# A change to a kernel

A Trainium2 kernel in raw Bass. Each change is traced through the code before it is run; then its result is given, and at the end why.

## The inputs

From the reference program:

~~~python
D_MODEL = 1024
BATCH = 1
SEQ = 1024
DEPTH = 2
CHUNK = 64
SSD_HEADS = 16
SSD_HEAD_DIM = 64
SSD_INNER = SSD_HEADS * SSD_HEAD_DIM
SSD_GROUPS = 2
SSD_STATE = 128
SSD_CONV = 4
SSD_CHUNK = CHUNK
SSD_CONV_DIM = SSD_INNER + 2 * SSD_GROUPS * SSD_STATE
SGU_BLOCK = 128
SGU_GROUPS = 8
SGU_WIDTH = 1024
SGU_GROUP_DIM = SGU_WIDTH // SGU_GROUPS
EVEN_IN = SSD_INNER + SSD_CONV_DIM + SSD_HEADS + 2 * SGU_WIDTH
EVEN_MIX = SSD_INNER + SGU_WIDTH
DIFF_HEADS = 8
DIFF_HEAD_DIM = 64
DIFF_V_DIM = 2 * DIFF_HEAD_DIM
DIFF_QK = DIFF_HEADS * 2 * DIFF_HEAD_DIM
Q_BLOCK = 128
D_FF = 4 * D_MODEL
DEEPNORM_ALPHA = (2 * DEPTH) ** 0.25
DEEPNORM_BETA = (8 * DEPTH) ** -0.25
N_EVEN = (DEPTH + 1) // 2
N_ODD = DEPTH // 2
LN_EPS = 1e-5
kernel_name = 'hybrid_ssd_sgu_diffattn_deepnorm'
~~~

The reference program's inputs, by name, type and shape:

~~~text
x: float32 [1, 1024, 1024]
even_w_in: float32 [1, 1024, 4624]
even_conv_w: float32 [1, 4, 1536]
even_conv_b: float32 [1, 1536]
even_dt_bias: float32 [1, 16]
even_a_log: float32 [1, 16]
even_d: float32 [1, 16]
even_ssd_norm_w: float32 [1, 1024]
even_sgu_ln_g: float32 [1, 1024]
even_sgu_ln_b: float32 [1, 1024]
even_sgu_w: float32 [1, 8, 128, 128]
even_sgu_b: float32 [1, 8, 128]
even_w_out: float32 [1, 2048, 1024]
odd_w_qkv: float32 [1, 1024, 3072]
odd_lambda_q1: float32 [1, 64]
odd_lambda_k1: float32 [1, 64]
odd_lambda_q2: float32 [1, 64]
odd_lambda_k2: float32 [1, 64]
odd_subln_w: float32 [1, 128]
odd_w_out: float32 [1, 1024, 1024]
ln_mix_g: float32 [2, 1024]
ln_mix_b: float32 [2, 1024]
ln_ffn_g: float32 [2, 1024]
ln_ffn_b: float32 [2, 1024]
mlp_w_up: float32 [2, 1024, 4096]
mlp_w_down: float32 [2, 4096, 1024]
~~~

## The kernel

This version passes the check below. Parts that the changes do not touch are left out, as marked.

~~~python
import math
from contextlib import ExitStack, contextmanager
import concourse.bass as bass
from concourse import mybir
F32 = mybir.dt.float32
F32R = mybir.dt.float32r
ALU = mybir.AluOpType
ACT = mybir.ActivationFunctionType
P = 128
D = 1024
SEQ = 1024
KT = D // P
TT = SEQ // P
HALF = 512
F_FF = 4 * D
HEADS = 16
HPT = 2
GROUPS = 2
TPG = KT // GROUPS
CONV = 4
CHUNK = 64
QK = D
SGU_G = 8
DIFF_H = 8
ALPHA = 4.0 ** 0.25
EPS = 1e-5
LAMBDA_INIT = 0.8 - 0.6 * math.exp(-0.3)
SCALE = 64 ** -0.5
NEG = -1e30
SHARED = 46400 // 4 + TT * D
COL_Z, COL_X = 0, D
COL_B = 2 * D
COL_C = COL_B + GROUPS * P
COL_DT = COL_C + GROUPS * P
COL_U = COL_DT + HEADS
COL_V = COL_U + D
N_DT, N_SSD = 0, 1
SSD_TILES = 2 + 2 * TPG
N_SGU = N_SSD + GROUPS * SSD_TILES
N_MLP0 = N_SGU + SGU_G
N_ATT = N_MLP0 + F_FF // P
N_MLP1 = N_ATT + 3 * DIFF_H
N_END = N_MLP1 + F_FF // P
Q_SSD = 0
Q_V = Q_SSD + KT
Q_SGU = Q_V + KT
Q_MLP0 = Q_SGU + SGU_G
Q_ATT = Q_MLP0 + F_FF // P
Q_MLP1 = Q_ATT + DIFF_H
Q_END = Q_MLP1 + F_FF // P
D_SSD = 0
D_SGU = D_SSD + KT // 2
D_MLP0 = D_SGU + SGU_G // 2
D_MLP1 = D_MLP0 + F_FF // P // 2
D_END = D_MLP1 + F_FF // P // 2
H_SGU = KT
H_MLP0 = H_SGU + SGU_G
H_MLP1 = H_MLP0 + F_FF // P
ROW_CW, ROW_CB, ROW_NW, ROW_SUB = 0, CONV * 12, CONV * 12 + 12, CONV * 12 + 20
ROWS = ROW_SUB + 1
SMALL = 11
DA, ACS, DT, DECAY, CHUNKDECAY = range(5)
ORDER = [7, 0, 6, 1, 5, 2, 4, 3]
BLOCKS = TT + 1
GROUP = ((0, 1, 6, 7), (2, 3, 4, 5))
UP_AT = {0: (0, 0), 1: (0, 1), 2: (1, 0), 3: (1, 1), 5: (2, 0), 7: (2, 1)}
SPLIT_AT = {1: 1, 3: 2, 5: 3}
UNITS = [(s, b) for gr in GROUP for s in gr for b in range(2)]
UNITS_AT = {0: (0, 0), 1: (0, 3), 2: (3, 6), 3: (6, 8), 4: (8, 10), 5: (10, 12), 6: (12, 14), 7: (14, 16)}
class Chain:
    def __init__(self, eng, sem):
        self.eng, self.sem, self.k, self.off = eng, sem, 0, 0
    def __call__(self, ins):
        ins.then_inc(self.sem, 1)
        self.k += 1
        self.eng.wait_ge(self.sem, self.off + self.k)
    @contextmanager
    def loop(self, times, steps):
        with self.eng.Fori(0, times) as i:
            off, k = self.off, self.k
            if steps:
                self.off = self.off + i * steps
            yield i
            assert self.k - k == steps, (self.k - k, steps)
            self.off, self.k = off, k + steps * times
class Index:
    def __init__(self, at, off=0, half=0):
        self.at, self.off, self.half = at, off, half
    def __add__(self, k):
        return Index(self.at + k, self.off, self.half)
    def count(self, k, per=1):
        return self.off * per + (self.at * per + k)
    @property
    def slot(self):
        return self.at % 2
    def filled(self):
        return self.half * 16 + 16 * (self.at // 2 + 1)
def build(nc, t, out):
    with ExitStack() as ctx:
        program(nc, ctx, t, out)
def program(nc, ctx, t, out):
    def sb(name, shape, dt=F32, at=None):
        return (at or ctx).enter_context(nc.sbuf_tensor(name, shape, dt))
    def sem(name):
        return ctx.enter_context(nc.semaphore(name))
    act_hi = sb("act_hi", [P, KT, SEQ], F32R)
    act_lo = sb("act_lo", [P, KT, SEQ], F32R)
    at = ExitStack()
    ysq_sum = sb("ysq_sum", [P, GROUPS, SEQ], at=at)
    ysq_new = sb("ysq_new", [P, SEQ], at=at)
    at.close()
    hid_hi = sb("hid_hi", [P, 2, SEQ], F32R)
    hid_lo = sb("hid_lo", [P, 2, SEQ], F32R)
    wu_raw = sb("wu_raw", [P, 2, KT, P])
    wu_hi = sb("wu_hi", [P, 2, KT, P], F32R)
# ... lines 116 to 130 left out
    ostat = sb("ostat", [P, 3, TT])
    def share(*tensors, at=None):
        at = at or ctx
        return [sb(name, shape, dt, at) for name, shape, dt in tensors]
    at = ExitStack()
    big, = share(("big", [P, TT, D], F32), at=at)
    ssd_at = ExitStack()
    upper, negmask, par, parj, parf = share(
        ("upper", [P, P], F32),
        ("negmask", [P, P], F32),
        ("par", [P, TT, 5, HEADS], F32), ("parj", [P, TT, 5, HPT], F32), ("parf", [P, 8], F32), at=ssd_at)
    tmp_at = ExitStack()
    rows, d_rows, d_rep, dtT, dtb, sp, a_row, lrow = share(
        ("rows", [ROWS, P], F32), ("d_rows", [KT, 2], F32), ("d_rep", [KT, P], F32), ("dtT", [HEADS, SEQ], F32),
        ("dtb", [HEADS, 1], F32), ("sp", [P, 6, P], F32), ("a_row", [P, HEADS], F32), ("lrow", [P, 4, 64], F32),
        at=tmp_at)
    tmp_at.close()
    cT, b_tok, cb, cin, xsT, x_dt, x_dec, c_dec, mt, state = share(
        ("cT", [P, SEQ], F32), ("b_tok", [P, TT, P], F32), ("cb", [P, SEQ], F32), ("cin", [P, CONV - 1 + SEQ], F32),
        ("xsT", [P, SEQ], F32), ("x_dt", [P, TT, P], F32), ("x_dec", [P, TT, P], F32), ("c_dec", [P, SEQ], F32),
        ("mt", [P, SEQ], F32), ("state", [P, TT, P], F32), at=tmp_at)
    tmp_at.close()
    ssd_at.close()
    vgam, vbet = share(("vgam", [P, D], F32), ("vbet", [P, D], F32), at=tmp_at)
    tmp_at.close()
    u_t, v_g, ws, wsT, bs = share(("u_t", [P, SEQ], F32), ("v_g", [P, TT, P], F32), ("ws", [P, P], F32),
                                  ("wsT", [P, P], F32), ("bs", [P, P], F32), at=tmp_at)
    tmp_at.close()
    at.close()
    relu_h, sq_h, gam, bet = share(("relu_h", [P, 2, HALF], F32), ("sq_h", [P, 2, HALF], F32),
                                   ("gam", [P, D], F32), ("bet", [P, D], F32), at=at)
    at.close()
    q_hi, q_lo, k_hi, k_lo, v_hi, v_lo, pt_hi, pt_lo = share(
        *[(f"{x}_{y}", [P, SEQ], F32R) for x in "qk" for y in ("hi", "lo")],
        *[(f"{x}_{y}", [P, TT, P], F32R) for x in ("v", "pt") for y in ("hi", "lo")], at=at)
    tab, e01 = share(("tab", [P, SEQ], F32), ("e01", [P, 2, BLOCKS * P], F32), at=at)
    at.close()
    sb("shared", [P, SHARED - TT * D])
    acc = sb("acc", [P, TT, D])
    qs = ((q_hi, q_lo), (hid_hi[:, 1, :], hid_lo[:, 1, :]))
    ks = ((k_hi, k_lo), (wd_hi[:, 1, :], wd_lo[:, 1, :]))
    vT = wd_raw[:, 1, :]
    osq = wd_raw[:, 1, 0:HALF]
    up_ps = [ctx.enter_context(nc.psum_tensor(f"up_ps{i}", [P, SEQ], F32)) for i in range(2)]
    dn_ps = [ctx.enter_context(nc.psum_tensor(f"dn_ps{i}", [P, SEQ], F32)) for i in range(2)]
# ... lines 176 to 198 left out
    ln_std = sem("ln_std")
    ln_done = sem("ln_done")
    dve_step = sem("dve_step")
    act_step = sem("act_step")
# ... lines 203 to 242 left out
    vg_ready = sem("vg_ready")
# ... lines 244 to 278 left out
    def halves(x):
        return x.rearrange("p (b n) -> p b n", b=2)
    def eight(ps):
        return ps[:, :].rearrange("p (k n) -> p k n", k=KT)
    def mlp_load(eng, load, l, n0):
        with eng.Fori(0, F_FF // P // 2) as i:
            for u in range(2):
                load(Index(n0 + u, i * 2, i), t["mlp_w_up"][l], (i * 2 + u) * P)
    def mlp_strips(eng, strip, l, q0):
        with eng.Fori(0, F_FF // P // 2) as i:
            for u in range(2):
                strip(Index(q0 + u, i * 2, i), t["mlp_w_down"][l], i * 2 * P + u * P)
    def ln_load(eng, number, gname, bname, l):
        eng.wait_ge(ln_done, TT * number)
        eng.dma_start(gam[:, :], t[gname][l].partition_broadcast(P)).then_inc(ln_in, 16)
        eng.dma_start(bet[:, :], t[bname][l].partition_broadcast(P)).then_inc(ln_in, 16)
    def ln_order(number):
        return [s for gr in GROUP for s in gr] if number == 3 else list(range(TT))
    def wait_piece(eng, p):
        if p % 4 == 3:
            eng.wait_ge(v_done, TT * (p // 4 + 1))
        else:
            eng.wait_ge(v_piece, p // 4 * 3 + p % 4 + 1)
    def ebuf(s):
        w = (s + 1) * P
        return slice(0, w) if s >= 4 else slice(BLOCKS * P - w, BLOCKS * P)
    def four(ps):
        return ps.rearrange("p (k n) -> p k n", k=4)
    def hid_group(hid, gr):
        pairs = hid[:, 0, :].rearrange("p (a n) -> p a n", n=2 * P)
        return pairs[:, 0:4:3, :] if gr == 0 else pairs[:, 1:3, :]
    def group_ps(ps, gr):
        return ps.rearrange("p (a n) -> p a n", n=2 * P)
    block = ctx.enter_context(nc.Block())
    @block.sync
    def _(sp_):
        def load(n, w, col):
            if n.at >= 2:
                sp_.wait_ge(wu_split, n.count(-1))
            sp_.dma_start(wu_raw[:, n.slot], w.rearrange("(k p) n -> p k n", p=P)[:, :, bass.ds(col, P)]
                          ).then_inc(wu_in[n.slot], 16)
        for i in range(4):
            sp_.dma_start(big[:, 2 * i:2 * i + 2, :], x_tok[:, 2 * i:2 * i + 2, :]).then_inc(x_in[i], 16)
        load(Index(N_DT), w_in, COL_DT)
        for g in range(GROUPS):
# ... lines 324 to 338 left out
        for s in range(TT):
            sp_.wait_ge(ln_done, TT * 4 + s + 1)
            sp_.dma_start(out_tok[:, s, :], acc[:, s, :]).then_inc(out_sent, 16)
        sp_.wait_ge(out_sent, 16 * TT)
    @block.gpsimd
    def _(pool):
        def strip(q, w, row):
            if q.at >= 2:
                pool.wait_ge(wd_split, q.count(-1))
            pool.dma_start(wd_raw[:, q.slot], w[bass.ds(row, P), :]).then_inc(wd_in[q.slot], 16)
        small = [
            (rows[ROW_CW:ROW_CB], t["even_conv_w"][0].rearrange("k (t p) -> (k t) p", p=P)),
# ... lines 351 to 359 left out
        for dst, src in small:
            pool.dma_start(dst, src).then_inc(small_in, 16)
        nc.gpsimd.memset(ident[:, :], 0.0).then_inc(consts, 1)
        nc.gpsimd.memset(upper[:, :], 1.0).then_inc(consts, 1)
        nc.gpsimd.memset(negmask[:, :], 0.0).then_inc(consts, 1)
        nc.gpsimd.memset(ones[:, :], 1.0).then_inc(consts, 1)
        pool.wait_ge(consts, 4)
        nc.gpsimd.affine_select(out=ident[:, :], in_=ident[:, :], compare_op=ALU.not_equal, fill=1.0, base=0,
                                pattern=[[-1, P]], channel_multiplier=1).then_inc(consts, 1)
        for m, fill in ((upper, 0.0), (negmask, NEG)):
            nc.gpsimd.affine_select(out=m[:, :], in_=m[:, :], compare_op=ALU.is_ge, fill=fill, base=0,
                                    pattern=[[1, P]], channel_multiplier=-1).then_inc(consts, 1)
        for j in range(2):
            strip(Index(Q_SSD + j), w_out0, j * P)
        sq_step = Chain(pool, pool_step)
        sq_step(nc.gpsimd.memset(ysq_sum[:, :, :], 0.0))
        for g in range(GROUPS):
            with sq_step.loop(TPG, 2) as j:
                pool.wait_ge(yg_ready, Index(g * TPG, j).count(1))
                y = big[:, bass.ds(j + g * TPG, 1), :].squeeze(1)
                sq_step(nc.gpsimd.tensor_tensor(ysq_new[:, :], y, y, ALU.mult))
                sq_step(nc.gpsimd.tensor_tensor(ysq_sum[:, g, :], ysq_sum[:, g, :], ysq_new[:, :], ALU.add))
        pool.wait_ge(rms_ready, 1)
        pool.dma_start(acc[:, :, :], x_tok).then_inc(acc_in, 16)
        pool.dma_start(vgam[:, :], t["even_sgu_ln_g"][0].partition_broadcast(P)).then_inc(ln_in, 16)
        pool.dma_start(vbet[:, :], t["even_sgu_ln_b"][0].partition_broadcast(P)).then_inc(ln_in, 16)
        for j in range(2, KT):
            strip(Index(Q_SSD + j), w_out0, j * P)
        for b in range(2):
            for kp in range(KT // 2):
                q = Q_V + b * (KT // 2) + kp
                pool.wait_ge(wd_split, q - 1)
                pool.dma_start(halves(wd_raw[:, q % 2]),
                               w_in[2 * kp * P:2 * (kp + 1) * P, COL_V + b * HALF:COL_V + (b + 1) * HALF]
                               .rearrange("(k p) n -> p k n", p=P)).then_inc(wd_in[q % 2], 16)
        pool.wait_ge(ln_done, TT)
        with pool.Fori(0, SGU_G // 2) as i:
            for u in range(2):
                g = i * 2 + u
                pool.dma_start(ws[:, :], t["even_sgu_w"][0].rearrange("g t s -> (g t) s")[bass.ds(g * P, P), :]
                               ).then_inc(g_in, 16)
                pool.dma_start(bs[0:1, :], t["even_sgu_b"][0][bass.ds(g, 1), :]).then_inc(g_in, 16)
                nc.gpsimd.tensor_copy(v_g[:, :, :], big[:, :, bass.ds(g * P, P)]).then_inc(vg_ready, 1)
                strip(Index(Q_SGU + u, i * 2, i), w_out0, i * 2 * P + (D + u * P))
                pool.wait_ge(mix_done, g + 1)
        ln_load(pool, 1, "ln_mix_g", "ln_mix_b", 0)
        mlp_strips(pool, strip, 0, Q_MLP0)
        nc.gpsimd.iota(tab[:, :], pattern=[[-1, SEQ]], base=SEQ - P, channel_multiplier=1,
                       allow_small_or_imprecise_dtypes=True).then_inc(tab_iota, 1)
        ln_load(pool, 2, "ln_ffn_g", "ln_ffn_b", 0)
        def att_strip(q, row):
            pool.wait_ge(wd_split, q.count(0))
            pool.dma_start(wd_raw[:, 0], w_out1[bass.ds(row, P), :]).then_inc(wd_in[q.slot], 16)
        with pool.Fori(0, DIFF_H // 2) as i:
            for u in range(2):
                att_strip(Index(Q_ATT + u, i * 2, i), i * 2 * P + u * P)
        pool.wait_ge(du_done, 2 * TT * DIFF_H)
        pool.wait_ge(wd_split, Q_MLP1)
        ln_load(pool, 3, "ln_mix_g", "ln_mix_b", 1)
        mlp_strips(pool, strip, 1, Q_MLP1)
        ln_load(pool, 4, "ln_ffn_g", "ln_ffn_b", 1)
    @block.tensor
    def _(pe):
        mm = nc.tensor.matmul
        def three(ps, hi, lo, mhi, mlo, start, stop):
            mm(ps, hi, mhi, start=start, stop=False)
            mm(ps, hi, mlo, start=False, stop=False)
            return mm(ps, lo, mhi, start=False, stop=stop)
        def up(n):
            pe.wait_ge(wu_split, n.count(1))
            for b in range(2):
                if n.at >= 2:
                    pe.wait_ge(up_free, n.count(b - 3, 2))
                for k in range(KT):
                    cut = slice(b * HALF, (b + 1) * HALF)
                    last = three(up_ps[n.slot][:, cut], wu_hi[:, n.slot, k, :], wu_lo[:, n.slot, k, :],
                                 act_hi[:, k, cut], act_lo[:, k, cut], k == 0, k == KT - 1)
                last.then_inc(up_done, 1)
        def down(d, width, q, h):
            pe.wait_ge(wd_split, q.count(width))
            for s in range(TT):
                if 8 * d.at + s >= 2:
                    pe.wait_ge(dn_free, d.count(s - 1, TT))
                for c in range(width):
                    if s == 0:
                        pe.wait_ge(hid_ready, h.count(c + 1))
                    w, row, tok = (q + c).slot, (c if width == 2 else q.slot), slice(s * P, (s + 1) * P)
                    for st, mv in ((hid_hi, wd_hi), (hid_hi, wd_lo), (hid_lo, wd_hi)):
                        for b in range(2):
                            cut = slice(b * HALF, (b + 1) * HALF)
                            last = mm(dn_ps[s % 2][:, cut], st[:, row, tok], mv[:, w, cut],
                                      start=(c == 0 and (st, mv) == (hid_hi, wd_hi)),
                                      stop=(c == width - 1 and st is hid_lo))
                last.then_inc(dn_done, 1)
        def transposes(src, number):
            for x, s in enumerate(ln_order(number)):
# ... lines 456 to 459 left out
                else:
                    pe.wait_ge(ln_done, TT * number + x + 1)
                for k in range(KT):
                    last = nc.tensor.transpose(up_ps[x % 2][:, k * P:(k + 1) * P], src[:, s, k * P:(k + 1) * P],
# ... lines 464 to 484 left out
        def feature_tile(g, j, more):
            J = Index(g * TPG, j)
            xn = Index(N_SSD + g * SSD_TILES + 2, j * 2, j)
            def running_sums(head, ps):
                for c in range(TT):
                    last = mm(ps[:, c * P:(c + 1) * P], parj[:, c, DA, head:head + 1].broadcast_to([P, P]),
                              upper[:, :], start=True, stop=True, skip_group_check=True)
                last.then_inc(cum_done, 1)
# ... lines 493 to 525 left out
        for g in range(GROUPS):
            n = N_SSD + g * SSD_TILES
            if g:
                pe.wait_ge(y_read, 5 * g)
            up(Index(n + 1))
            pe.wait_ge(silu_done, 6 * g + 1)
            if g == 0:
# ... lines 533 to 539 left out
            last.then_inc(bt_done, 1)
            up(Index(n + 2))
            turns = TPG - g
            with pe.Fori(0, turns) as j:
                feature_tile(g, j, True)
            if g:
                feature_tile(g, turns, False)
        for g in range(GROUPS):
            pe.wait_ge(pool_step, 1 + 2 * TPG * (g + 1))
# ... lines 549 to 560 left out
                for kk in range(2):
                    k = 2 * kp + kk
                    cut = slice(kk * HALF, (kk + 1) * HALF)
                    for s in range(TT):
                        if b and k == 0:
                            pe.wait_ge(v_evac, s + 1)
                        tok = slice(s * P, (s + 1) * P)
                        ps = (up_ps, dn_ps)[s // 4][s % 4 // 2][:, (s % 2) * HALF:(s % 2 + 1) * HALF]
                        last = three(ps, act_hi[:, k, tok], act_lo[:, k, tok], wd_hi[:, q % 2, cut],
                                     wd_lo[:, q % 2, cut], k == 0, k == KT - 1)
                        if k == KT - 1:
                            last.then_inc(v_done, 1)
                if k < KT - 1:
                    last.then_inc(v_piece, 1)
        pe.wait_ge(v_evac, 2 * TT)
        with pe.Fori(0, SGU_G // 2) as i:
            for u in range(2):
                g = Index(u, i * 2)
                up(Index(N_SGU + u, i * 2, i))
                pe.wait_ge(g_in, g.count(32, 32))
                if u:
                    pe.wait_ge(uy_ready, g.count(0))
                else:
                    pe.wait_ge(dn_free, Index(D_SGU, i).count(0, TT))
                nc.tensor.transpose(dn_ps[0][:, 0:P], ws[:, :], ident[:, :]).then_inc(ws_t, 1)
                for b in range(2):
                    mm(dn_ps[1][:, b * HALF:(b + 1) * HALF].rearrange("p (c t) -> p c t", t=P), ones[0:1, :],
                       bs[0:1, :].unsqueeze(1).broadcast_to([1, HALF // P, P]), start=True, stop=False,
                       skip_group_check=True)
                pe.wait_ge(ws_ready, g.count(1))
                pe.wait_ge(vg_ready, g.count(1))
                for b in range(TT):
                    last = mm(dn_ps[1][:, b * P:(b + 1) * P], v_g[:, b, :], wsT[:, :], start=False, stop=True,
                              skip_group_check=True)
                last.then_inc(mix_done, 1)
            down(Index(D_SGU, i), 2, Index(Q_SGU, i * 2, i), Index(H_SGU, i * 2))
        def mlp(n0, q0, d0, h0):
            with pe.Fori(0, F_FF // P // 2) as i:
                for u in range(2):
                    up(Index(n0 + u, i * 2, i))
                down(Index(d0, i), 2, Index(q0, i * 2, i), Index(h0, i * 2))
        transposes(acc, 1)
        mlp(N_MLP0, Q_MLP0, D_MLP0, H_MLP0)
        transposes(acc, 2)
        pt_ps, o_ps = up_ps[0][:, 0:HALF], up_ps[0][:, HALF:SEQ]
        fill_ps, unit_ps = up_ps[1][:, 0:HALF], up_ps[1][:, HALF:SEQ]
        def up_half(n, b):
            if b == 0:
                pe.wait_ge(wu_split, n.count(1))
            pe.wait_ge(up_free, n.count(b, 2))
            for k in range(KT):
                last = three(fill_ps, wu_hi[:, n.slot, k, :], wu_lo[:, n.slot, k, :],
                             act_hi[:, k, b * HALF:(b + 1) * HALF], act_lo[:, k, b * HALF:(b + 1) * HALF],
                             k == 0, k == KT - 1)
            last.then_inc(up_done, 1)
        def scores(parity, k):
            s = ORDER[k]
            width = (s + 1) * P
            (qh, ql), (kh, kl) = qs[parity], ks[parity]
            for m in range(2):
                d = slice(m * 64, (m + 1) * 64)
                for at in range(0, width, HALF):
                    cut = slice(at, min(at + HALF, width))
                    last = three(dn_ps[m][:, cut], qh[d, s * P:(s + 1) * P], ql[d, s * P:(s + 1) * P],
                                 kh[d, cut], kl[d, cut], True, True)
            last.then_inc(s_done, 1)
        def units(H, at, to):
            for x in range(at, to):
                s, b = UNITS[x]
                pe.wait_ge(du_free, H.count(x, 2 * TT)) if H.at or x else None
                for st, mv in ((hid_hi, wd_hi), (hid_hi, wd_lo), (hid_lo, wd_hi)):
                    last = mm(unit_ps, st[:, 0, s * P:(s + 1) * P], mv[:, 0, b * HALF:(b + 1) * HALF],
                              start=(mv is wd_hi and st is hid_hi), stop=(st is hid_lo))
                last.then_inc(du_done, 1)
        def sums_of_squares(H, gr):
            pe.wait_ge(osq_done, H.count(gr + 1, 2))
            for c in range(4):
                last = mm(unit_ps[:, c:c + 1], osq[:, c * P:(c + 1) * P], ones[:, 0:1], start=True, stop=True,
                          skip_group_check=True)
            last.then_inc(osum_done, 1)
        def head(H, parity, n, down, more):
            prev = H + -1
            for k in range(TT):
                s = ORDER[k]
                K = k
# ... lines 646 to 730 left out
    def _(act):
        fn = nc.scalar.activation
        def round_up_weights(n):
            act.wait_ge(wu_in[n.slot], n.filled())
            if n.at >= 2:
                act.wait_ge(up_done, n.count(-2, 2))
            fn(wu_hi[:, n.slot], wu_raw[:, n.slot], ACT.Copy).then_inc(wu_rounded, 1)
        def round_strip(q):
            act.wait_ge(wd_in[q.slot], q.filled())
            fn(wd_hi[:, q.slot], wd_raw[:, q.slot], ACT.Copy).then_inc(wd_rounded, 1)
        def round_act(number, x):
            act.wait_ge(tr_done, TT * number + x + 1)
            s = ln_order(number)[x]
            fn(act_hi[:, :, s * P:(s + 1) * P], eight(up_ps[x % 2]), ACT.Copy).then_inc(tr_rounded, 1)
        def deviation(number, x):
            act.wait_ge(ln_var, TT * number + x + 1)
            m = moments[:, ln_order(number)[x], 2:3]
            fn(m, m, ACT.Sqrt).then_inc(ln_std, 1)
# ... lines 749 to 771 left out
        def conv_in(n, conv):
            for b in range(2):
                act.wait_ge(up_done, n.count(b + 1, 2))
                if b == 0 and conv.at >= 1:
                    act.wait_ge(conv_done, conv.count(0))
                fn(cin[:, CONV - 1 + b * HALF:CONV - 1 + (b + 1) * HALF], up_ps[n.slot][:, b * HALF:(b + 1) * HALF],
                   ACT.Copy).then_inc(up_free, 1)
        def silu_conv(conv, x):
            act.wait_ge(conv_done, conv.count(1))
            fn(x, x, ACT.Silu).then_inc(silu_done, 1)
        act.wait_ge(par_ready, 2)
        for g in range(GROUPS):
# ... lines 784 to 794 left out
            def feature_tile(j, more):
                J = Index(g * TPG, j)
# ... lines 797 to 805 left out
                for head in range(HPT):
# ... lines 807 to 813 left out
                    fn(c_dec[:, :], dn_ps[1 - head][:, :], ACT.Exp).then_inc(cexp_done, 1)
                if more:
                    round_up_weights(xn + 3)
            turns = TPG - g
            with act.Fori(0, turns) as j:
                feature_tile(j, True)
            if g:
                feature_tile(turns, False)
        act.wait_ge(rms_var, 1)
        fn(rms[:, :, :], rms[:, :, :], ACT.Sqrt).then_inc(rms_std, 1)
        for c in range(2):
            round_strip(Index(Q_SSD + c))
        for m in range(KT // 2):
            if m:
                act.wait_ge(dn_done, TT * (D_SSD + m))
            for c in range(2):
                j = 2 * m + c
                if m:
                    round_strip(Index(Q_SSD + j))
                fn(hid_hi[:, c, :], big[:, j, :], ACT.Copy, scale=feat[:, ROW_NW + j:ROW_NW + j + 1]
                   ).then_inc(hid_rounded, 1)
            if m == 0:
                act.wait_ge(acc_in, 16)
                for s in range(TT):
                    fn(acc[:, s, :], acc[:, s, :], ACT.Copy, scale=ALPHA).then_inc(acc_ready, 1)
        def v_out(b):
            for s in range(TT):
                act.wait_ge(v_done, b * TT + s + 1)
                ps = (up_ps, dn_ps)[s // 4][s % 4 // 2][:, (s % 2) * HALF:(s % 2 + 1) * HALF]
                fn(big[:, s, b * HALF:(b + 1) * HALF], ps, ACT.Gelu).then_inc(v_evac, 1)
        for p in range(KT):
            if p < 2:
                act.wait_ge(dn_done, TT * D_SGU)
            else:
                wait_piece(act, p - 2)
            if p == KT // 2 + 1:
                v_out(0)
            round_strip(Index(Q_V + p))
        v_out(1)
        for s in range(TT):
            deviation(0, s)
        with act.Fori(0, SGU_G // 2) as i:
            for u in range(2):
                n = Index(N_SGU + u, i * 2, i)
                h = Index(KT + u, i * 2)
                round_up_weights(n + 1)
                act.wait_ge(dn_done, Index(D_SGU, i).count(0, TT))
                round_strip(Index(Q_SGU + u, i * 2, i))
                act.wait_ge(hid_ready, h.count(0))
                for b in range(2):
                    act.wait_ge(up_done, n.count(b + 1, 2))
                    fn(u_t[:, b * HALF:(b + 1) * HALF], up_ps[n.slot][:, b * HALF:(b + 1) * HALF], ACT.Gelu
                       ).then_inc(up_free, 1)
                act.wait_ge(uy_ready, Index(u, i * 2).count(1))
                fn(hid_hi[:, u, :], u_t[:, :], ACT.Copy).then_inc(hid_rounded, 1)
        def mlp(n0, q0, d0, h0, l):
            def turn(i, last):
                for u in range(2):
                    n = Index(n0 + u, i * 2, i)
                    h = Index(h0 + u, i * 2)
                    tile = Index(l * (F_FF // P) + u, i * 2)
                    if not (last and u):
                        round_up_weights(n + 1)
                    act.wait_ge(dn_done, Index(d0, i).count(0, TT))
                    round_strip(Index(q0 + u, i * 2, i))
                    act.wait_ge(hid_ready, h.count(0))
                    for b in range(2):
                        cut = slice(b * HALF, (b + 1) * HALF)
                        act.wait_ge(up_done, n.count(b + 1, 2))
                        fn(relu_h[:, b, :], up_ps[n.slot][:, cut], ACT.Relu).then_inc(up_free, 1)
                        act.wait_ge(up_free, n.count(b + 1, 2))
                        fn(hid_hi[:, u, cut], relu_h[:, b, :], ACT.Square).then_inc(sq_rounded, 1)
            turns = F_FF // P // 2
            with act.Fori(0, turns - l) as i:
                turn(i, False)
            if l:
                turn(turns - 1, True)
        def norm(number):
            for x in range(TT):
                deviation(number, x)
            if number < 4:
                for x, s in enumerate(ln_order(number)):
                    round_act(number, x)
                    fn(acc[:, s, :], acc[:, s, :], ACT.Copy, scale=ALPHA).then_inc(acc_ready, 1)
        norm(1)
        mlp(N_MLP0, Q_MLP0, D_MLP0, H_MLP0, 0)
        norm(2)
        pt_ps, o_ps = up_ps[0][:, 0:HALF], up_ps[0][:, HALF:SEQ]
        fill_ps = up_ps[1][:, 0:HALF]
        def half_out(n, c, b, parity):
            if c < 2:
                act.wait_ge(up_done, (n + c).count(b + 1, 2))
                fn((qs, ks)[c][parity][0][:, b * HALF:(b + 1) * HALF], fill_ps, ACT.Copy).then_inc(qkv_rounded, 1)
        def weights(H, k, parity):
            act.wait_ge(negmax, H.count(k + 1, TT))
            for m in range(2):
                e = e01[:, m, ebuf(ORDER[k])]
                last = fn(e, e, ACT.Exp, bias=cols[:, 2 + m:3 + m], scale=SCALE, accum_out=cols[:, 4 + m:5 + m])
            last.then_inc(e_done, 1)
        def group_out(H, gr):
            act.wait_ge(o_done, H.count(gr + 1, 2))
            fn(osq, o_ps, ACT.Square).then_inc(osq_done, 1)
            fn(hid_group(hid_hi, gr), group_ps(o_ps, gr), ACT.Copy, scale=feat[:, ROW_SUB:ROW_SUB + 1]
               ).then_inc(hid_rounded_att, 1)
        def deviations(H):
            act.wait_ge(os_ready, H.count(1))
            fn(ostat[:, 1, :], ostat[:, 1, :], ACT.Sqrt).then_inc(os_std, 1)
        def head(H, parity, n, down, more):
            prev = H + -1
            for k in range(TT):
                w = ORDER[k] + 1
                def last_blocks():
                    if w > 4:
                        act.wait_ge(ptb_done, H.count(k // 2 + 1, 4))
                        fn(pt_hi[:, 4:w, :], four(pt_ps)[:, 0:w - 4, :], ACT.Copy).then_inc(ptb_rounded, 1)
# ... lines 929 to 957 left out
        def round_att_strip(H):
            q = Index(Q_ATT + H.at, H.off, H.half)
            act.wait_ge(wd_in[q.slot], q.filled())
            fn(wd_hi[:, 0], wd_raw[:, 0], ACT.Copy).then_inc(wd_rounded, 1)
# ... lines 962 to 981 left out
    def _(dve):
        ts, tt, stt = nc.vector.tensor_scalar, nc.vector.tensor_tensor, nc.vector.scalar_tensor_tensor
        step = Chain(dve, dve_step)
        def split_up_weights(n):
            dve.wait_ge(wu_rounded, n.count(1))
            tt(wu_lo[:, n.slot], wu_raw[:, n.slot], wu_hi[:, n.slot], ALU.subtract).then_inc(wu_split, 1)
        def split_strip(q):
            dve.wait_ge(wd_rounded, q.count(1))
            tt(wd_lo[:, q.slot], wd_raw[:, q.slot], wd_hi[:, q.slot], ALU.subtract).then_inc(wd_split, 1)
        def split_act(number, x):
            dve.wait_ge(tr_rounded, TT * number + x + 1)
            s = ln_order(number)[x]
            cut = slice(s * P, (s + 1) * P)
            tt(act_lo[:, :, cut], eight(up_ps[x % 2]), act_hi[:, :, cut], ALU.subtract).then_inc(tr_split, 1)
        def half_stats(s, b, src):
            nc.vector.bn_stats(stats[:, s, b, :], src[:, s, b * HALF:(b + 1) * HALF]).then_inc(stats_done, 1)
        def variance(number, x, src, first=0):
            s = ln_order(number)[x]
            m = moments[:, s]
            for b in range(first, 2):
                half_stats(s, b, src)
            dve.wait_ge(stats_done, 2 * (TT * number + x + 1) if number else TT + x + 1)
            step(nc.vector.bn_aggr(m[:, 0:2], stats[:, s].rearrange("p b c -> p (b c)")))
            ts(m[:, 2:3], m[:, 1:2], EPS, None, ALU.add).then_inc(ln_var, 1)
        def add_down(d, scale=None, norm=None):
            for s in range(TT):
                dve.wait_ge(dn_done, d.count(s + 1, TT))
# ... lines 1009 to 1018 left out
            if norm:
                dve.wait_ge(dn_free, d.count(TT, TT))
                variance(norm, TT - 1, acc)
        def norm(number, src, gain, bias):
            dve.wait_ge(ln_in, 32 * (number + 1))
            for x, s in enumerate(ln_order(number)):
                m = moments[:, s]
                dve.wait_ge(ln_std, TT * number + x + 1)
                nc.vector.reciprocal(m[:, 3:4], m[:, 2:3])
                step(stt(src[:, s, :], src[:, s, :], m[:, 0:1], gain[:, :], ALU.subtract, ALU.mult))
                stt(src[:, s, :], src[:, s, :], m[:, 3:4], bias[:, :], ALU.mult, ALU.add).then_inc(ln_done, 1)
                if x and 0 < number < 4:
                    split_act(number, x - 1)
            if 0 < number < 4:
                split_act(number, TT - 1)
# ... lines 1034 to 1048 left out
        dve.wait_ge(sp_act, 1)
        ts(one_e, e, 1.0, None, ALU.add).then_inc(sp_dve, 1)
        dve.wait_ge(sp_dve, 1)
        step(ts(rest, one_e, -1.0, None, ALU.add))
# ... lines 1053 to 1060 left out
        def ch(x):
            return x.rearrange("p (c h) -> p c h", h=HEADS)
# ... lines 1063 to 1071 left out
        def feature_params(tile):
            step(nc.vector.tensor_copy(parf[:, 0:CONV + 1], feat[:, 0:ROW_NW].rearrange("p (k f) -> p k f", f=12)
                                       [:, :, bass.ds(tile, 1)].squeeze(2)))
        def conv(n, x):
            dve.wait_ge(up_free, n.count(2, 2))
            step(ts(x, cin[:, 0:SEQ], parf[:, 0:1], parf[:, CONV:CONV + 1], ALU.mult, ALU.add))
            for k in range(1, CONV):
                ins = stt(x, cin[:, k:k + SEQ], parf[:, k:k + 1], x, ALU.mult, ALU.add)
                step(ins) if k < CONV - 1 else ins.then_inc(conv_done, 1)
        def decay_products(J, head):
            dve.wait_ge(mexp_done, J.count(head + 1, HPT))
            tt(mt[:, :], mt[:, :], cb[:, :], ALU.mult)
            dve.wait_ge(cexp_done, J.count(head + 1, HPT))
            tt(c_dec[:, :], c_dec[:, :], cT[:, :], ALU.mult).then_inc(mc_ready, 1)
        def tile_heads(first):
            nc.vector.tensor_copy(parj[:, :, :, :], par[:, :, :, bass.ds(first, HPT)]).then_inc(parj_ready, 1)
        dve.wait_ge(par_ready, 2)
        tile_heads(0)
        step(nc.vector.memset(cin[:, 0:CONV - 1], 0.0))
        for g in range(GROUPS):
# ... lines 1092 to 1103 left out
            def feature_tile(j, more):
                J = Index(g * TPG, j)
# ... lines 1106 to 1111 left out
                for head in range(HPT):
# ... lines 1113 to 1138 left out
                    else:
                        decay_products(J, 1)
                if more:
                    tile_heads(j * HPT + (g * TPG + 1) * HPT)
                    split_up_weights(xn + 3)
                dve.wait_ge(y_done, J.count(HPT, HPT))
                stt(xsT[:, :], xsT[:, :], parf[:, 5:6], up_ps[0][:, :], ALU.mult, ALU.add).then_inc(y_read, 1)
                dve.wait_ge(y_read, J.count(g + 2))
                dve.wait_ge(up_free, (xn + 1).count(2, 2))
                y = big[:, bass.ds(j + g * TPG, 1), :].squeeze(1)
                tt(y, y, xsT[:, :], ALU.mult).then_inc(yg_ready, 1)
            turns = TPG - g
            with step.loop(turns, 11) as j:
                feature_tile(j, True)
            if g:
                feature_tile(turns, False)
        dve.wait_ge(ysq_used, 1)
        ts(rms[:, :, :].rearrange("p g s -> p (g s)"), dn_ps[0][:, 0:GROUPS * TT], 1.0 / (TPG * P), EPS,
# ... lines 1157 to 1160 left out
        for m in range(KT // 2):
            for c in range(2):
                j = 2 * m + c
                split_strip(Index(Q_SSD + j))
                dve.wait_ge(hid_rounded, j + 1)
                stt(hid_lo[:, c, :], big[:, j, :], feat[:, ROW_NW + j:ROW_NW + j + 1], hid_hi[:, c, :],
                    ALU.mult, ALU.subtract).then_inc(hid_ready, 1)
            if m == 0:
                dve.wait_ge(acc_ready, TT)
            add_down(Index(D_SSD + m), lambda s: rms[:, m // 2, s:s + 1])
        for p in range(KT):
            split_strip(Index(Q_V + p))
            if p > KT // 2:
                for s in range((p - 5) * 3, min((p - 4) * 3, TT)):
                    dve.wait_ge(v_evac, s + 1)
                    half_stats(s, 0, big)
        for s in range(TT):
            dve.wait_ge(v_evac, TT + s + 1)
            variance(0, s, big, 1)
        norm(0, big, vgam, vbet)
        step(nc.vector.memset(wsT[64:P, 0:64], 0.0))
        def sgu(i, norm):
            for u in range(2):
                n = Index(N_SGU + u, i * 2, i)
                g = Index(u, i * 2)
                split_up_weights(n + 1)
                split_strip(Index(Q_SGU + u, i * 2, i))
                dve.wait_ge(ws_t, g.count(1))
                nc.vector.tensor_copy(wsT[0:64, :], dn_ps[0][0:64, 0:P])
                nc.vector.tensor_copy(wsT[64:P, 64:P], dn_ps[0][64:P, 64:P]).then_inc(ws_ready, 1)
                dve.wait_ge(up_free, n.count(2, 2))
                dve.wait_ge(mix_done, g.count(1))
                tt(u_t[:, :], u_t[:, :], dn_ps[1][:, :], ALU.mult).then_inc(uy_ready, 1)
                dve.wait_ge(hid_rounded, Index(KT + u, i * 2).count(1))
                tt(hid_lo[:, u, :], u_t[:, :], hid_hi[:, u, :], ALU.subtract).then_inc(hid_ready, 1)
            add_down(Index(D_SGU, i), norm=norm)
        with dve.Fori(0, SGU_G // 2 - 1) as i:
            sgu(i, None)
        sgu(SGU_G // 2 - 1, 1)
        norm(1, acc, gam, bet)
        def mlp(n0, q0, d0, l):
            dve.wait_ge(acc_ready, TT * (1 + n0_round[n0]))
            def turn(i, last=False):
                for u in range(2):
                    n = Index(n0 + u, i * 2, i)
                    tile = Index(l * (F_FF // P) + u, i * 2)
                    if not (last and u and l):
                        split_up_weights(n + 1)
                    split_strip(Index(q0 + u, i * 2, i))
                    for b in range(2):
                        cut = slice(b * HALF, (b + 1) * HALF)
                        dve.wait_ge(up_free, n.count(b + 1, 2))
                        tt(sq_h[:, b, :], relu_h[:, b, :], relu_h[:, b, :], ALU.mult).then_inc(sq_done, 1)
                        dve.wait_ge(sq_done, tile.count(b + 1, 2))
                        dve.wait_ge(sq_rounded, tile.count(b + 1, 2))
                        ins = tt(hid_lo[:, u, cut], sq_h[:, b, :], hid_hi[:, u, cut], ALU.subtract)
                    ins.then_inc(hid_ready, 1)
                add_down(Index(d0, i), norm=2 + 2 * l if last else None)
            turns = F_FF // P // 2
            with dve.Fori(0, turns - 1) as i:
                turn(i)
            turn(turns - 1, last=True)
        n0_round = {N_MLP0: 1, N_MLP1: 3}
        mlp(N_MLP0, Q_MLP0, D_MLP0, 0)
        norm(2, acc, gam, bet)
        dve.wait_ge(tab_iota, 1)
        step(ts(e01[:, 0, 0:SEQ], tab[:, :], -0.5 / SCALE, None, ALU.mult))
        step(stt(tab[:, :], tab[:, :], 0.5 / SCALE, e01[:, 0, 0:SEQ], ALU.mult, ALU.min))
        step(nc.vector.memset(tab[0:64, SEQ - 64:SEQ], NEG))
        pt_ps, o_ps = up_ps[0][:, 0:HALF], up_ps[0][:, HALF:SEQ]
        fill_ps, unit_ps = up_ps[1][:, 0:HALF], up_ps[1][:, HALF:SEQ]
        def half_out(n, H, c, b, parity):
            cut = slice(b * HALF, (b + 1) * HALF)
            if c < 2:
                hi, lo = (qs, ks)[c][parity]
                dve.wait_ge(qkv_rounded, H.count(2 * c + b + 1, 4))
                tt(lo[:, cut], fill_ps, hi[:, cut], ALU.subtract).then_inc(up_free, 1)
            else:
                dve.wait_ge(up_done, (n + c).count(b + 1, 2))
                nc.vector.tensor_copy(vT[:, cut], fill_ps).then_inc(up_free, 1)
        def biased(H, k):
            w = (ORDER[k] + 1) * P
            dve.wait_ge(s_done, H.count(k + 1, TT))
            nc.vector.memset(spare[:, :], 0.0)
            for m in range(2):
                last = nc.vector.tensor_tensor_reduce(e01[:, m, ebuf(ORDER[k])], dn_ps[m][:, 0:w], tab[:, SEQ - w:SEQ],
                                                      1.0, -3e38, ALU.add, ALU.max, cols[:, m:m + 1])
            last.then_inc(s_biased, 1)
            dve.wait_ge(s_biased, H.count(k + 1, TT))
            ts(cols[:, 2:4], cols[:, 0:2], -SCALE, None, ALU.mult).then_inc(negmax, 1)
        def combine(H, k, parity):
            s = ORDER[k]
            dve.wait_ge(e_done, H.count(k + 1, TT))
            nc.vector.reciprocal(inv0[:, parity, s:s + 1], cols[:, 4:5])
            step(nc.vector.reciprocal(cols[:, 6:7], cols[:, 5:6]))
            step(stt(cols[:, 7:8], cols[:, 4:5], lam[:, 3:4], cols[:, 6:7], ALU.mult, ALU.mult))
            stt(e01[:, 0, ebuf(s)], e01[:, 1, ebuf(s)], cols[:, 7:8], e01[:, 0, ebuf(s)], ALU.mult, ALU.add
                ).then_inc(attn_ready, 1)
        def group_lo(H, gr):
            dve.wait_ge(hid_rounded_att, H.count(gr + 1, 2))
            stt(hid_group(hid_lo, gr), group_ps(o_ps, gr), feat[:, ROW_SUB:ROW_SUB + 1], hid_group(hid_hi, gr),
                ALU.mult, ALU.subtract).then_inc(o_read, 1)
        def group_sums(H, gr, parity):
            at = 4 * gr
            dve.wait_ge(osum_done, H.count(gr + 1, 2))
            for lo in range(2):
                g2 = GROUP[gr][2 * lo]
                step(tt(ostat[:, 0, g2:g2 + 2], unit_ps[:, 2 * lo:2 * lo + 2], inv0[:, parity, g2:g2 + 2], ALU.mult))
                last = tt(ostat[:, 0, g2:g2 + 2], ostat[:, 0, g2:g2 + 2], inv0[:, parity, g2:g2 + 2], ALU.mult)
            last.then_inc(os_dve, 1)
        def factors(H, parity):
            dve.wait_ge(os_dve, H.count(2, 2))
            ts(ostat[:, 1, :], ostat[:, 0, :], 1.0 / P, EPS, ALU.mult, ALU.add).then_inc(os_ready, 1)
            dve.wait_ge(os_std, H.count(1))
            step(nc.vector.reciprocal(ostat[:, 1, :], ostat[:, 1, :]))
            step(stt(ostat[:, 2, :], ostat[:, 1, :], 1.0 - LAMBDA_INIT, inv0[:, parity, :], ALU.mult, ALU.mult))
        def units(H, at, to):
            for x in range(at, to):
                s, b = UNITS[x]
                cut = slice(b * HALF, (b + 1) * HALF)
                dve.wait_ge(du_done, H.count(x + 1, 2 * TT))
                if H.at:
                    dve.wait_ge(du_free, (H + -1).count(x + 1, 2 * TT))
                stt(acc[:, s, cut], unit_ps, ostat[:, 2, s:s + 1], acc[:, s, cut], ALU.mult, ALU.add
                    ).then_inc(du_free, 1)
        def split_att_strip(H):
            dve.wait_ge(wd_rounded, Index(Q_ATT + H.at, H.off).count(1))
            tt(wd_lo[:, 0], wd_raw[:, 0], wd_hi[:, 0], ALU.subtract).then_inc(wd_split, 1)
        def head(H, parity, n, down, more):
            prev = H + -1
            for k in range(TT):
                w = ORDER[k] + 1
                def first_blocks():
                    dve.wait_ge(pt_rounded, H.count(k + 1, TT))
                    tt(pt_lo[:, 0:min(w, 4), :], four(pt_ps)[:, 0:min(w, 4), :], pt_hi[:, 0:min(w, 4), :], ALU.subtract
                       ).then_inc(pt_ready, 1)
# ... lines 1297 to 1304 left out
                def last_blocks():
                    dve.wait_ge(ptb_rounded, H.count(k // 2 + 1, 4))
                    tt(pt_lo[:, 4:w, :], four(pt_ps)[:, 0:w - 4, :], pt_hi[:, 4:w, :], ALU.subtract
                       ).then_inc(ptb_ready, 1)
# ... lines 1309 to 1374 left out
_INS = ['x', 'even_w_in', 'even_conv_w', 'even_conv_b', 'even_dt_bias', 'even_a_log', 'even_d', 'even_ssd_norm_w',
# ... lines 1376 to 1378 left out
def kernel(**inputs):
# ... lines 1380 to 1384 left out
    for name in _INS:
        a = np.ascontiguousarray(inputs[name])
        arrays[f"in_{name}"] = a
        aps[name] = nc.dram_tensor(f"in_{name}", a.shape, mybir.dt.from_np(a.dtype), kind="ExternalInput").ap()
    out = nc.dram_tensor("out", arrays["in_x"].shape, F32, kind="ExternalOutput").ap()
# ... lines 1390 to 1393 left out
~~~

## The check

Each version is built for the chip and then run in the instruction-level simulator with its race detector on. The run must end, and the outputs must be finite and agree with the reference within bounds. A version can fail by a data race, a semaphore race, a deadlock, NaN or inf, wrong values, a read of memory that it has not written, or a refusal by the build. The simulator fills memory that was never written with NaN and refuses most reads of bytes that still belong to an earlier tile.

## Change 1, to the kernel above

~~~diff
--- before.py
+++ after.py
@@ -153,8 +153,9 @@
     ssd_at.close()
     vgam, vbet = share(("vgam", [P, D], F32), ("vbet", [P, D], F32), at=tmp_at)
     tmp_at.close()
-    u_t, v_g, ws, wsT, bs = share(("u_t", [P, SEQ], F32), ("v_g", [P, TT, P], F32), ("ws", [P, P], F32),
-                                  ("wsT", [P, P], F32), ("bs", [P, P], F32), at=tmp_at)
+    u_t, wsT, _, v_g, ws, bs = share(
+        ("u_t", [P, SEQ], F32), ("wsT", [P, P], F32), ("under_vbet", [P, D - P], F32), ("v_g", [P, TT, P], F32),
+        ("ws", [P, P], F32), ("bs", [P, P], F32), at=tmp_at)
     tmp_at.close()
     at.close()
     relu_h, sq_h, gam, bet = share(("relu_h", [P, 2, HALF], F32), ("sq_h", [P, 2, HALF], F32),
@@ -392,15 +393,17 @@
                 pool.dma_start(halves(wd_raw[:, q % 2]),
                                w_in[2 * kp * P:2 * (kp + 1) * P, COL_V + b * HALF:COL_V + (b + 1) * HALF]
                                .rearrange("(k p) n -> p k n", p=P)).then_inc(wd_in[q % 2], 16)
-        pool.wait_ge(ln_done, TT)
         with pool.Fori(0, SGU_G // 2) as i:
             for u in range(2):
                 g = i * 2 + u
                 pool.dma_start(ws[:, :], t["even_sgu_w"][0].rearrange("g t s -> (g t) s")[bass.ds(g * P, P), :]
                                ).then_inc(g_in, 16)
                 pool.dma_start(bs[0:1, :], t["even_sgu_b"][0][bass.ds(g, 1), :]).then_inc(g_in, 16)
-                nc.gpsimd.tensor_copy(v_g[:, :, :], big[:, :, bass.ds(g * P, P)]).then_inc(vg_ready, 1)
                 strip(Index(Q_SGU + u, i * 2, i), w_out0, i * 2 * P + (D + u * P))
+                for b in range(2):
+                    pool.wait_ge(ln_done, TT // 2 * (b + 1))
+                    nc.gpsimd.tensor_copy(v_g[:, 4 * b:4 * b + 4, :], big[:, 4 * b:4 * b + 4, bass.ds(g * P, P)]
+                                          ).then_inc(vg_ready, 1)
                 pool.wait_ge(mix_done, g + 1)
         ln_load(pool, 1, "ln_mix_g", "ln_mix_b", 0)
         mlp_strips(pool, strip, 0, Q_MLP0)
@@ -573,10 +576,11 @@
                 if k < KT - 1:
                     last.then_inc(v_piece, 1)
         pe.wait_ge(v_evac, 2 * TT)
-        with pe.Fori(0, SGU_G // 2) as i:
+        for u in range(2):
+            up(Index(N_SGU + u))
+        def sgu(i, more):
             for u in range(2):
                 g = Index(u, i * 2)
-                up(Index(N_SGU + u, i * 2, i))
                 pe.wait_ge(g_in, g.count(32, 32))
                 if u:
                     pe.wait_ge(uy_ready, g.count(0))
@@ -588,12 +592,17 @@
                        bs[0:1, :].unsqueeze(1).broadcast_to([1, HALF // P, P]), start=True, stop=False,
                        skip_group_check=True)
                 pe.wait_ge(ws_ready, g.count(1))
-                pe.wait_ge(vg_ready, g.count(1))
+                pe.wait_ge(vg_ready, g.count(2, 2))
                 for b in range(TT):
                     last = mm(dn_ps[1][:, b * P:(b + 1) * P], v_g[:, b, :], wsT[:, :], start=False, stop=True,
                               skip_group_check=True)
                 last.then_inc(mix_done, 1)
+                if more:
+                    up(Index(N_SGU + 2 + u, i * 2, i))
             down(Index(D_SGU, i), 2, Index(Q_SGU, i * 2, i), Index(H_SGU, i * 2))
+        with pe.Fori(0, SGU_G // 2 - 1) as i:
+            sgu(i, True)
+        sgu(SGU_G // 2 - 1, False)
         def mlp(n0, q0, d0, h0):
             with pe.Fori(0, F_FF // P // 2) as i:
                 for u in range(2):
@@ -849,14 +858,17 @@
             if p == KT // 2 + 1:
                 v_out(0)
             round_strip(Index(Q_V + p))
+        round_up_weights(Index(N_SGU + 1))
         v_out(1)
         for s in range(TT):
             deviation(0, s)
-        with act.Fori(0, SGU_G // 2) as i:
+        act.wait_ge(ln_done, TT)
+        def sgu(i, more):
             for u in range(2):
                 n = Index(N_SGU + u, i * 2, i)
                 h = Index(KT + u, i * 2)
-                round_up_weights(n + 1)
+                if more or u == 0:
+                    round_up_weights(n + 2)
                 act.wait_ge(dn_done, Index(D_SGU, i).count(0, TT))
                 round_strip(Index(Q_SGU + u, i * 2, i))
                 act.wait_ge(hid_ready, h.count(0))
@@ -866,6 +878,9 @@
                        ).then_inc(up_free, 1)
                 act.wait_ge(uy_ready, Index(u, i * 2).count(1))
                 fn(hid_hi[:, u, :], u_t[:, :], ACT.Copy).then_inc(hid_rounded, 1)
+        with act.Fori(0, SGU_G // 2 - 1) as i:
+            sgu(i, True)
+        sgu(SGU_G // 2 - 1, False)
         def mlp(n0, q0, d0, h0, l):
             def turn(i, last):
                 for u in range(2):
@@ -1174,6 +1189,7 @@
                 for s in range((p - 5) * 3, min((p - 4) * 3, TT)):
                     dve.wait_ge(v_evac, s + 1)
                     half_stats(s, 0, big)
+        split_up_weights(Index(N_SGU + 1))
         for s in range(TT):
             dve.wait_ge(v_evac, TT + s + 1)
             variance(0, s, big, 1)
@@ -1183,7 +1199,8 @@
             for u in range(2):
                 n = Index(N_SGU + u, i * 2, i)
                 g = Index(u, i * 2)
-                split_up_weights(n + 1)
+                if norm is None or u == 0:
+                    split_up_weights(n + 2)
                 split_strip(Index(Q_SGU + u, i * 2, i))
                 dve.wait_ge(ws_t, g.count(1))
                 nc.vector.tensor_copy(wsT[0:64, :], dn_ps[0][0:64, 0:P])
~~~

### Trace

1. Hunks in order.
 - Layout: `wsT` moves to the first 512 B after `u_t`, a 3584 B filler follows, then `v_g`, `ws`, `bs`.
 - Pool: the `ln_done` wait before the loop goes; `v_g` is copied in two halves, each behind its own `ln_done` wait, with two `vg_ready` increments per group.
 - PE: two `up` calls precede the loop, later ones move after the mix matmuls, and the last trip is peeled.
 - ACT: `round_up_weights(N_SGU + 1)` comes early, the loop rounds `n + 2`, a wait on `ln_done` is added, and the last trip is peeled.
 - DVE: an early `split_up_weights`, then `n + 2` inside `sgu`.

2. Space, with offsets counted after `big` (32768 B). `u_t` 0-4096, `wsT` 4096-4608, filler 4608-8192, `v_g` 8192-12288, `ws` 12288-12800, `bs` 12800-13312. The sum is 32768 + 13312 = 46080 B. `SHARED - TT * D` is 11600 words, or 46400 B, so `acc` begins above with 320 B spare. `vgam` lies under `u_t`; `vbet` (4096-8192) lies under `wsT` and the filler only.

3. Is anything live under `ws`, `bs` and `v_g` once the Pool wait is gone? The SSD tensors last placed there are `b_tok` (8032-12128) and `cb` (12128-16224), since `upper` to `parf` take 3936 B and `cT` 4096 B. Pool has passed `pool.wait_ge(rms_ready, 1)`. DVE reaches the rms step only after its own `cb` products and after `dve.wait_ge(ysq_used, 1)`, which belongs to the PE work behind the SSD loops. The line raising `rms_ready` is left out, but its place as the guard for the `vgam`, `vbet` and `acc` loads over the same SSD tensors is printed. The `ws` and `bs` DMAs touch neither `vgam` nor `vbet`.

4. Does `strip(Q_SGU)` now load too early? Q_SGU = 16. The strip waits for `wd_split` 15, so strip 14, the last user of raw slot 0, has been split, and its ACT rounding precedes that split. Rounding into `wd_hi[0]` is another matter: the V matmuls read it. ACT gets there only after `v_out(1)`, which waits for `v_done` 16. That holds.

5. Pool copies. For b=0 the wait is `ln_done` 4. `ln_order(0)` is 0..7 and DVE increments once per tile, so tiles 0-3 of `big` are final; b=1 waits for 8. DVE may be writing tiles 4-7 during the first copy, and these are disjoint bytes. The first copy writes `v_g` at 8192 and up, clear of the still-read `vbet`. One engine raises `ln_done`, so the value 4 has one meaning.

6. `vg_ready`: PE waits `g.count(2, 2)`, which is 2, 4, 6, ..., 16 for groups 0..7. Pool has made exactly 2(g+1) increments by then and cannot make more before `mix_done` g+1. Both halves are therefore needed, whatever order the Q7 cores finish in. The next overwrite of `v_g`, `ws` and `bs` also follows `mix_done`.

7. Weight numbering. N_SGU = 21 and N_MLP0 = 29. The old loop rounded and split 22..29, one per `u`. The new sequence is 22 early, 23 and 24 in trip 0, 25 and 26, 27 and 28, then 29 in the peeled trip at u=0 only. On DVE the condition is `norm is None or u == 0`; trips 0..2 pass None and the last passes 1, so it matches ACT. MLP begins with 30 on both. The counts agree.

8. Early weight 22. ACT waits slot 0 `filled()` = 16*(11+1) = 192, the twelve even loads 0..22, and `up_done` 2*22-2 = 42, which is `up(20)` complete. Its load needs `wu_split` 21, met after split 20. The sync lines that issue these loads are left out. DVE splits 22 before variance, and neither side depends on `v_out(1)`. PE waits `v_evac` 16, then `up(21)` into `up_ps[1]` and `up(22)` into `up_ps[0]`. The latter asks for `wu_split` 23 and `up_free` 41, 42, the reads of tile 20.

9. Trip 0, u=0. ACT rounds 23 after `up_done` 44, already coming from `up(21)`. After `ln_done` 8 it writes `u_t` from `up_ps[1]`, `up_free` reaching 44. DVE splits 23, copies `wsT` and raises `ws_ready`. PE mixes, raises `mix_done` 1, then runs `up(23)`, asking `wu_split` 24 and `up_free` 43, 44. All of these come without needing anything later from PE.

10. Trip 0, u=1. ACT rounds 24 on `up_done` 46 from `up(22)`. Its Gelu waits for `hid_ready` 9, so DVE has finished reading `u_t`. PE waits `uy_ready` 1, mixes, and runs `up(24)` on `up_free` 45, 46, then `down`. DVE needs nothing from PE beyond `mix_done` 2 to go on, and `down` waits for `hid_ready` afterwards. No cycle appears.

11. Middle and last. In trip 1, ACT rounds 25 on `up_done` 48, from `up(23)` in trip 0. Trip 2 issues `up(27)` and `up(28)`. The peeled trip rounds 29 on `up_done` 56, which `up(27)` supplies. PE does no `up` there, and the MLP starts at `up(29)`. `Index(23 + u, 2i, i)` keeps slots 1 and 0, and off*2 adds 4 per trip, matching two halves of two tiles.

12. Does `up(23)` disturb the mix result? It writes `up_ps` banks, while DVE reads `dn_ps[1]`. The accumulation there is complete at `mix_done`, and neither a bank nor a zero region is shared.

13. `u_t` over `vgam`: the old order came through the strip issued after `ln_done`. That path has gone, and the added `act.wait_ge(ln_done, TT)` replaces it. ACT has issued all eight `deviation(0, s)` before that wait, so DVE's `norm(0)` can finish.

14. `wsT` over `vbet`: the memset of `wsT[64:P, 0:64]` directly follows the last `norm(0)` instruction, which reads `vbet` in full, and no wait stands between. This is a write after a read on one engine. The Trainium skill's PSUM page gives VectorE a strict FIFO queue, and the Vector page's same-engine warning concerns a read after a write. With one ordered stream the earlier reads lead the later write. No other engine reads `vbet`; its DMA was awaited through `ln_in`. The `wsT` copies follow the `step` wait on the memset. This is the least firmly guarded place, yet no concrete violation shows.

15. Later users. `ln_load(1)` writes `gam` and `bet` inside `big` after Pool's `mix_done` 8, so all `v_g` copies are complete. `add_down` and parts of the transposes are left out and unaltered by these counts.

16. Weighing: counts, slots and bytes close. The riskiest new access is the `wsT` memset over `vbet`, covered by DVE order alone; next is ACT's `u_t` write over `vgam`, closed by `act.wait_ge(ln_done, TT)`. The forecast is that the version passes.

Verdict before the run: it passes the check (chance of passing: 84 in 100).

### Result

The version failed with a data race.

~~~text
RaceCondition: Single-core race (core 0)
WRITE(wsT) without proper synchronization with prior op READ(vbet) which is DVE instruction #542, but this WRITE is only synchronized with DVE instructions through #541.
Prior Instruction I-7771 : DVE TensorScalarPtr wait:S[dve_step]>=133 out=[dt.float32@big_set+7168:[[8192, 128], [1, 1024]]] in=[dt.float32@big_set+7168:[[8192, 128], [1, 1024]], dt.float32@moments_set+31:[[32, 128], [1, 1]], dt.float32@vbet_set:[[1024, 128], [1, 1024]]] op0=AluOpType.mult reverse0=False op1=AluOpType.add reverse1=False apply_transpose=False is_tensor_scalar_addr=False is_scalar_tensor_tensor=True is_tensor_tensor_scan=False negate_second_output=False  update:S[ln_done]++1
Current Instruction I-7772 : DVE Memset out=[dt.float32@wsT_set+8192:[[128, 64], [1, 64]]] mode=Const constant=0  update:S[dve_step]++1
~~~

## Trying a fix

The earlier access is DVE #542, I-7771: the second `stt` of `norm(0)` for tile 7 (`big_set+7168`), which reads `vbet` and raises `ln_done`. The later one, I-7772, is the memset of `wsT[64:P, 0:64]`. The last wait before both is `dve_step` 133, raised by the first `stt`, so the memset is ordered only through #541. The layout line of change 1 put `wsT` over the first 512 B of `vbet`, formerly under `v_g`. Step 14 named this place but took issue order for completion. The memset needs `ln_done` 8, the completion of all eight readers. A wait there keeps the new layout; moving `wsT` would undo it. `u_t` over `vgam` already has ACT's wait, and `v_g`, `ws` and `bs` lie clear of both.

~~~diff
--- before.py
+++ after.py
@@ -1195,4 +1195,5 @@
             variance(0, s, big, 1)
         norm(0, big, vgam, vbet)
+        dve.wait_ge(ln_done, TT)
         step(nc.vector.memset(wsT[64:P, 0:64], 0.0))
         def sgu(i, norm):
~~~

`norm(0)` raises `ln_done` eight times, once behind each read of `vbet`, so the wait for `TT` orders the memset and the later `wsT` copies after all of them. DVE issued those increments itself and needs nothing more to complete them, so no deadlock arises; `norm(1)` increments come later on DVE. No count or space changes. The remaining risk is a second fault in left-out lines, such as an SSD read under `ws` or `bs`. Chance of passing: 90 in 100.

The patched version passed the check.

The run confirms that one wait on the last reader's own increment closes the race, and that no second fault that the check finds lay behind it; the patched version was not run on a chip. It cures the fault and keeps the whole change; DVE only waits for that read to finish. "moving `wsT` would undo it" overstates: placed in front of `u_t`, over the first 512 B of `vgam`, it would keep the early copies and the 46080 B, and the `step` waits already cover every read of `vgam` (not run). A place after `v_g` does not fit, since 46592 B exceed the 46400 B reserved.

## Why change 1 failed

The message sets the rule: a DVE write over bytes that an earlier DVE instruction reads needs a wait or an explicit drain, not queue order alone. In the passing kernel `wsT` stood at bytes 8704-9216 after `big`, past `vbet`, so placement protected the same memset.

On a chip, harm is unlikely (not run). By the Trainium skill's model of held Vector instructions, an output starting in another quadrant than the previous SBUF output waits until all earlier ones finish. The memset starts at partition 64 and the read's output at partition 0, so it is held. The skill's measured same-engine hazard is read after write.

The trace in hindsight. Step 14 went wrong. It found the exact pair and noted that "no wait stands between", then closed it with "With one ordered stream the earlier reads lead the later write." Strict FIFO was taken as order of completion for the checker.

The printed code pointed to the failure. `Chain` waits after every step on one engine, and `norm` leaves its last `stt` outside it. The change adds `act.wait_ge(ln_done, TT)` for the ACT write over `vgam`, while DVE got no such wait for `vbet`; the patched version adds it. Step 16 named the memset the riskiest access and still let it pass.

The quadrant hold, which speaks for the chip, was not used. The byte sums of step 2 and the weight numbers of step 7 hold.

To carry over. When a layout change puts a tensor over one that the same engine has just read, check that a wait on the increment of that last read, or of a later compute instruction of that engine, or an explicit drain, stands before the first write. The checker does not take DVE queue order as that wait.
